# A change to a kernel

A Trainium2 kernel in Tile. Each change is traced through the code before it is run; then its result is given, and at the end why.

## The inputs

From the reference program:

~~~python
D_MODEL = 1024
BATCH = 1
SEQ = 128
DEPTH = 2
DEC_BATCH = 1
DEC_SEQ = 1024
PAST_LEN = 128
GRID_W = 64
N_MIXERS = 2
N_A = (DEPTH + 1) // 2
N_B = DEPTH // 2
HG_HEADS = 8
HG_DK = D_MODEL // HG_HEADS
HG_DV = D_MODEL // HG_HEADS
SCAN_CHUNK = 64
MIX_CHUNK = 128
ROWS_PER_CHUNK = MIX_CHUNK // GRID_W
CM_GROUPS = 8
CM_GROUP_W = D_MODEL // CM_GROUPS
D_FF = 4 * D_MODEL
N_MOD = 6
EPS = 1e-6
kernel_name = "hybrid_hgrn2_chunkmlp_diffusion_step"
_first_inputs = setup_inputs
_narrow_inputs = setup_inputs
~~~

The reference program's inputs, by name, type and shape:

~~~text
x_prompt: float32 [1, 128, 1024]
x_sample: float32 [1, 1024, 1024]
state_hgrn: float32 [1, 1, 2, 8, 128, 128]
c: float32 [1, 1024]
c_ctx: float32 [1024]
ada_w: float32 [2, 1024, 6144]
ada_b: float32 [2, 6144]
norm_mix_g: float32 [2, 1024]
norm_mlp_g: float32 [2, 1024]
mlp_w1: float32 [2, 1024, 4096]
mlp_w2: float32 [2, 4096, 1024]
hgrn_w_in: float32 [1, 1024, 5120]
hgrn_lb_logits: float32 [2, 2, 1024]
hgrn_onorm_g: float32 [1, 8, 128]
hgrn_w_out: float32 [1, 1024, 1024]
cm_w_in: float32 [1, 1024, 2048]
cm_ln_g: float32 [1, 1024]
cm_ln_b: float32 [1, 1024]
cm_w_s: float32 [1, 8, 128, 128]
cm_b_s: float32 [1, 8, 128]
cm_w_out: float32 [1, 1024, 1024]
final_norm_g: float32 [1024]
~~~

## The kernel

This version passes the check below. Parts that the changes do not touch are left out, as marked.

~~~python
from contextlib import ExitStack
import concourse.bass as bass
import concourse.tile as tile
from concourse import mybir
from concourse._compat import with_exitstack
F32 = mybir.dt.float32
F32R = mybir.dt.float32r
U8 = mybir.dt.uint8
AF = mybir.ActivationFunctionType
ALU = mybir.AluOpType
PSUM = bass.MemoryType.PSUM
EPS = 1e-6
T = 1152
NC = 9
TB = 384
NTB = 3
KD = 8
V_NORM_MIX = 0
V_NORM_MLP = 16
V_FINAL = 32
V_LN_G = 40
V_LN_B = 48
V_ONORM = 56
V_LOGIT = 64
V_COND = 96
V_ADA_B = 112
V_COLS = 208
def cut(t, off, dims):
    a = t[:]
    return bass.AP(a.tensor, a.offset + off, [list(a.ap[0])] + [list(d) for d in dims])
# ... lines 31 to 55 left out
):
    nc = tc.nc
    const = ctx.enter_context(tc.tile_pool(name="const", bufs=1))
    big = ctx.enter_context(tc.tile_pool(name="big", bufs=1))
    wpool = ctx.enter_context(tc.tile_pool(name="wpool", bufs=2))
    scr = ctx.enter_context(tc.tile_pool(name="scr", bufs=4))
    psum = ctx.enter_context(tc.tile_pool(name="psum", bufs=4, space=PSUM))
    vec_sb = const.tile([128, V_COLS], F32, name="vec_sb")
    nc.sync.dma_start(out=vec_sb, in_=vecs)
    id_sb = const.tile([128, 128], F32, name="id_sb")
    sel_sb = const.tile([128, 6], F32, name="sel_sb")
    pick = const.tile([128, 4], F32R, name="pick")
    mask_sb = const.tile([128, 5, 32], U8, name="mask_sb")
    ones_d = const.tile([128, 128], F32, name="ones_d")
    ones_h = const.tile([128, 128], F32, name="ones_h")
    eps_sb = const.tile([128, 1], F32, name="eps_sb")
    sc32 = const.tile([128, KD, 32], F32, name="sc32")
    sgc = const.tile([128, KD, 2], F32, name="sgc")
    mod = const.tile([128, 2, 48, 2], F32, name="mod")
    amod = const.tile([128, 4, KD, 2], F32, name="amod")
    lb = const.tile([128, 16], F32, name="lb")
    oml = const.tile([128, 16], F32, name="oml")
    lbm = const.tile([128, 16], F32, name="lbm")
# ... lines 79 to 86 left out
    def alloc_x():
        for k in range(KD):
            t = big.tile([128, T], F32, tag="X", name=f"x{k}", bufs=KD)
            xtiles[k] = t
    def ptile(name):
        return big.tile([128, TB], F32R, tag="P", name=name, bufs=48)
    def stile(name, n=TB):
        return scr.tile([128, n], F32, tag="s", name=name)
    def zps(name):
        return psum.tile([128, TB], F32, tag="z", name=name)
    def gps(name):
        return psum.tile([128, TB], F32, tag="g", name=name, bufs=3)
    def ranges(j):
        return [(0, 128, 0), (128, TB, 1)] if j == 0 else [(0, TB, 1)]
    def tbs(j):
        return slice(j * TB, (j + 1) * TB)
    specs = []
# ... lines 104 to 106 left out
    for part in range(2):
        for p in range(4):
            specs.append((w_out[part, p], [2, 4, 128], nc.vector if part == 0 else nc.gpsimd))
    def mlp_specs(l):
        for b in range(8):
            for n in range(4):
                specs.append((w1[l, 4 * b + n], [KD, 128], nc.gpsimd if b == 0 else nc.vector))
            for p in range(4):
                specs.append((w2[l, b, p], [2, 4, 128], nc.gpsimd if b == 7 else nc.vector))
# ... lines 116 to 124 left out
    wextra = []
    wrot = [0]
    raws = {}
    whl = {}
    wstate = {"load": 0, "split": 0, "use": 0}
    def w_load():
        i = wstate["load"]
        if i >= len(specs):
            return
        src, shape, _ = specs[i]
        raw = wpool.tile([128] + shape, F32, tag="raw", name="wraw", bufs=2)
        nc.sync.dma_start(out=raw, in_=src)
        raws[i] = raw
        wstate["load"] += 1
    def w_split():
        i = wstate["split"]
        if i >= len(specs):
            return
        if wstate["load"] <= i:
            w_load()
        _, shape, eng = specs[i]
        if wextra:
            wrot[0] = (wrot[0] + 1) % 4
            pool, sfx = (wextra[0], "x") if wrot[0] < 2 else (wpool, "")
        else:
            pool, sfx = wpool, ""
        raw = raws.pop(i)
        hi = pool.tile([128] + shape, F32R, tag="wh" + sfx, name="whi")
        lo = pool.tile([128] + shape, F32R, tag="wl" + sfx, name="wlo")
        nc.scalar.activation(hi, raw, AF.Copy)
        eng.tensor_tensor(out=lo, in0=raw, in1=hi.bitcast(F32), op=ALU.subtract)
        whl[i] = (hi, lo)
        wstate["split"] += 1
        while wstate["load"] < min(len(specs), wstate["split"] + (2 if wextra else 1)):
            w_load()
    def w_next():
        i = wstate["use"]
        wstate["use"] += 1
        while wstate["split"] <= i:
            w_split()
        return whl.pop(i)
    def w_ahead(depth=None):
        d = depth if depth is not None else (3 if wextra else 1)
        n = 0
        while wstate["split"] < wstate["use"] + d and n < 2:
            w_split()
            n += 1
    def mm3(ps, wh, wl, act, n, k0=0, k1=None):
        for k in range(k0, n if k1 is None else k1):
            ah, al = act(k)
            nc.tensor.matmul(ps, wh(k), ah, start=(k == 0), stop=False)
            nc.tensor.matmul(ps, wh(k), al, start=False, stop=False)
            nc.tensor.matmul(ps, wl(k), ah, start=False, stop=(k == n - 1))
    def mm_k(ps, w, act):
        mm3(ps, lambda k: w[0][:, k, :], lambda k: w[1][:, k, :], act, KD)
    def mm_p(ps, w, n2, act):
        mm3(ps, lambda k: w[0][:, n2, k, :], lambda k: w[1][:, n2, k, :], act, 4)
    def split(dst_h, dst_l, src, eng):
        nc.scalar.activation(dst_h, src, AF.Copy)
        eng.tensor_tensor(out=dst_l, in0=src, in1=dst_h.bitcast(F32), op=ALU.subtract)
    ada_pool = [wpool, "raw", 2]
    def ada_load(l, s, k0, per):
        pool, tag, bufs = ada_pool
        raw = pool.tile([128, per, 512], F32, tag=tag, name="adar", bufs=bufs)
        kp, k2 = divmod(k0, 2)
        nc.sync.dma_start(out=raw, in_=ada_w[s, kp, :, k2:k2 + per, :])
        return raw
    def ada_gen(slabs, depth=1, tag="n", per=2):
        todo = [(l, s, k0) for l, s in slabs for k0 in range(0, KD, per)]
        bufs = 1 if tag == "n" else 3
        ahead = [ada_load(*t, per) for t in todo[:depth]]
        ps = None
        for i, (l, s, k0) in enumerate(todo):
            yield
            if k0 == 0:
                ps = psum.tile([128, 512], F32, tag=tag, name="adaps", bufs=bufs)
            raw = ahead.pop(0)
            for k2 in range(per):
                kk = k0 + k2
                g = kk % 4
                nc.tensor.matmul(ps[32 * g:32 * g + 32, :], sc32[:, kk, :], raw[:, k2, :],
                                 start=(kk < 4), stop=(kk >= 4))
            if i + depth < len(todo):
                ahead.append(ada_load(*todo[i + depth], per))
            if k0 + per == KD:
                sbs = []
                for hf in range(2):
                    sb = stile("adas", 256)
                    nc.scalar.activation(sb, ps[:, hf * 256:(hf + 1) * 256], AF.Copy)
                    sbs.append(sb)
                yield
                pt = psum.tile([128, 4, 2], F32, tag=tag, name="adapt", bufs=bufs)
                for q in range(4):
                    nc.tensor.matmul(pt[:, q, :], sbs[q // 2][:, (q % 2) * 128:(q % 2 + 1) * 128], sel_sb[:, 0:2],
                                     start=True, stop=True)
                c0 = V_ADA_B + 48 * l + 4 * s
                nc.vector.tensor_tensor(out=mod[:, l, 4 * s:4 * s + 4, :], in0=pt,
                                        in1=vec_sb[:, c0:c0 + 4].unsqueeze(2).to_broadcast([128, 4, 2]), op=ALU.add)
    def ada_vec(l, s0, per, load, bc_tile, part):
        n = 48 - s0
        todo = [(qt, g) for qt in range(4) for g in range(n // per)]
        ahead = [load(*t) for t in todo[:2 // per or 1]]
        bc = None
        for i, (qt, g) in enumerate(todo):
            if g == 0:
                bc = bc_tile()
                for hf in range(2):
                    row = stile("row", 256)
                    nc.sync.dma_start(out=row, in_=crow[qt, hf].to_broadcast([128, 256]))
                    b = bc[:, hf * 256:(hf + 1) * 256]
                    yield
                    nc.scalar.activation(b, row, AF.Sigmoid)
                    nc.vector.tensor_tensor(out=b, in0=b, in1=row, op=ALU.mult)
            raw = ahead.pop(0)
            for p in range(per):
                if p % 2 == 0:
                    yield
                s = s0 + per * g + p
                for c in range(2):
                    acc = mod[:, l, s, c:c + 1] if qt == 0 else part[:, s - s0, c:c + 1]
                    junk = psum.tile([128, 256], F32, tag="g", name="junk", bufs=3)
                    nc.vector.scalar_tensor_tensor(out=junk, in0=raw[:, p], scalar=1.0,
                                                   in1=bc[:, c * 256:(c + 1) * 256],
                                                   op0=ALU.mult, op1=ALU.mult, accum_out=acc)
            j = i + (2 // per or 1)
            if j < len(todo):
                ahead.append(load(*todo[j]))
            if g == n // per - 1:
                c0 = V_ADA_B + 48 * l + s0
                add = part if qt else vec_sb[:, c0:c0 + n].unsqueeze(2).to_broadcast([128, n, 2])
                nc.vector.tensor_tensor(out=mod[:, l, s0:], in0=mod[:, l, s0:], in1=add, op=ALU.add)
    def ada_vec0():
        def load(qt, g):
            raw = wpool.tile([128, 4, 256], F32, tag="raw", name="adav", bufs=2)
            nc.sync.dma_start(out=raw, in_=ada_w0[qt, g])
            return raw
        def bc_tile():
            return psum.tile([128, 512], F32, tag="n", name="bc", bufs=1)
        return ada_vec(0, 16, 4, load, bc_tile, mod[:, 1, 16:, :])
    def ada_vec1(pool):
        part = pool.tile([128, 48, 2], F32, name="part")
        def load(qt, s):
            raw = pool.tile([128, 1, 256], F32, tag="ada", name="adav", bufs=2)
            nc.sync.dma_start(out=raw, in_=ada_w1[qt, s])
            return raw
        def bc_tile():
            return pool.tile([128, 512], F32, tag="bc", name="bc", bufs=1)
        return ada_vec(1, 0, 1, load, bc_tile, part)
    def make_a(i, k0=0, k1=KD):
        l, sub = divmod(i, 2)
        sc = mod[:, l, 24 * sub + 8 + k0:24 * sub + 8 + k1, :]
        g0 = (V_NORM_MIX if sub == 0 else V_NORM_MLP) + 8 * l
        g = vec_sb[:, g0 + k0:g0 + k1].unsqueeze(2).to_broadcast([128, k1 - k0, 2])
        nc.vector.scalar_tensor_tensor(out=amod[:, i, k0:k1], in0=sc, scalar=1.0, in1=g, op0=ALU.add, op1=ALU.mult)
    accs = {}
    sq_pool = [scr, "s", 4]
    def sq_step(j, k, eng=None):
        xs = xtiles[k][:, tbs(j)]
        if j not in accs:
            acc = scr.tile([128, TB], F32, tag="acc", name="acc", bufs=1)
            nc.scalar.activation(acc, xs, AF.Square)
            accs[j] = acc
        else:
            p, tag, n = sq_pool
            sq = p.tile([128, TB], F32, tag=tag, name="sq", bufs=n)
            nc.scalar.activation(sq, xs, AF.Square)
            (eng or (nc.vector if k == 7 else nc.gpsimd)).tensor_tensor(out=accs[j], in0=accs[j], in1=sq, op=ALU.add)
    rstds = {}
    def rms_fin(j, pool=None):
        ss = psum.tile([128, TB], F32, tag="n", name="ss", bufs=1)
        nc.tensor.matmul(ss, ones_d, accs.pop(j), start=True, stop=True)
        r = (pool or scr).tile([128, TB], F32, tag="rstd", name="rstd", bufs=1)
        nc.scalar.activation(r, ss, AF.Sqrt, bias=eps_sb[:, 0:1])
        nc.vector.reciprocal(r, r)
        rstds[j] = r
    H = {}
    def norm_a(i, j, k):
# ... lines 302 to 305 left out
        t = stile("nt")
        hh = ptile("hh")
        for a, b, c in ranges(j):
            sl = slice(j * TB + a, j * TB + b)
            av = amod[:, i, k, c:c + 1]
            bv = mod[:, l, 24 * sub + k, c:c + 1]
            nc.vector.scalar_tensor_tensor(out=t[:, a:b], in0=xtiles[k][:, sl], scalar=av, in1=r[:, a:b],
                                           op0=ALU.mult, op1=ALU.mult)
            nc.scalar.activation(hh[:, a:b], t[:, a:b], AF.Identity, bias=bv)
        return t, hh
    def norm_b(i, j, k, t, hh):
        l, sub = divmod(i, 2)
        hl = ptile("hl")
        for a, b, c in ranges(j):
            bv = mod[:, l, 24 * sub + k, c:c + 1]
            nc.vector.scalar_tensor_tensor(out=hl[:, a:b], in0=t[:, a:b], scalar=bv,
                                           in1=hh[:, a:b].bitcast(F32), op0=ALU.add, op1=ALU.subtract)
        H[k, j] = (hh, hl)
    def norm_gen(i, j, fin=True, k0=0, k1=KD):
        if fin:
# ... lines 326 to 328 left out
        for k in range(k0, k1):
            cur = norm_a(i, j, k)
            if last:
                norm_b(i, j, k - 1, *last)
                yield
            last = cur
        norm_b(i, j, k1 - 1, *last)
        yield
    def drain(g):
        for _ in g:
            pass
    def step(g):
        next(g, None)
    def hact(j):
        return lambda k: H[k, j]
    def resid(l, m, n, j, ps):
        for a, b, c in ranges(j):
            xs = xtiles[n][:, j * TB + a:j * TB + b]
            g = mod[:, l, 8 * m + n, c:c + 1]
            nc.vector.scalar_tensor_tensor(out=xs, in0=ps[:, a:b], scalar=g, in1=xs, op0=ALU.mult, op1=ALU.add)
    def qstep(queue):
        while queue:
            try:
                next(queue[0])
                return True
            except StopIteration:
                queue.pop(0)
        return False
    def qdrain(queue):
        while qstep(queue):
            pass
    def idle():
        return iter(())
    def first_groups(body, pend):
        ws = [w_next()]
        for j in range(NTB):
            for i in range(3):
                if j == 0 and i > 0:
                    ws.append(w_next())
                if i == 0 and j < 2:
                    while len(pend) > 2 - j:
                        qstep(pend)
                body(i, ws[i], j)
                if j == 2 and i > 0:
                    w_split()
                for _ in range(3):
                    qstep(pend)
                if j == 1 and i == 2:
                    qdrain(pend)
    def tail_groups(bodies, make_norm, per_step, lag, per_w):
        queue = []
        for j in range(NTB):
            for n, body in enumerate(bodies):
                if j and n == lag:
                    queue.append(make_norm(j - 1))
                body(j)
                for _ in range(per_step):
                    qstep(queue)
                if j == 0 and n == 0:
                    w_ahead()
                if j == NTB - 1 and n >= per_w and n % per_w == 0:
                    w_split()
        queue.append(make_norm(NTB - 1))
        return queue
    with tc.manual_schedule():
        l0 = vec_sb[:, V_LOGIT:V_LOGIT + 16]
        l1 = vec_sb[:, V_LOGIT + 16:V_LOGIT + 32]
        nc.vector.tensor_tensor(out=lbm, in0=l0, in1=l1, op=ALU.max)
        nc.vector.tensor_tensor(out=lb, in0=l0, in1=lbm, op=ALU.subtract)
        nc.vector.tensor_tensor(out=oml, in0=l1, in1=lbm, op=ALU.subtract)
        nc.scalar.activation(lb, lb, AF.Exp)
        nc.scalar.activation(oml, oml, AF.Exp)
        nc.vector.tensor_tensor(out=oml, in0=oml, in1=lb, op=ALU.add)
        nc.vector.reciprocal(lbm, oml)
        nc.vector.tensor_tensor(out=lb, in0=lb, in1=lbm, op=ALU.mult)
        nc.vector.tensor_scalar(out=oml, in0=lb, scalar1=-1.0, scalar2=1.0, op0=ALU.mult, op1=ALU.add)
        alloc_x()
        nc.sync.dma_start(out=sel_sb, in_=sel)
        nc.vector.tensor_copy(pick, sel_sb[:, 2:6])
        for k in range(KD):
            nc.sync.dma_start(out=xtiles[k][:, tbs(0)], in_=xT[k, :, tbs(0)])
        zp0 = {}
        with tc.tile_pool(name="start", bufs=14, reuse_waits="tile") as sp:
            ada_pool[:] = [sp, "ada", 14]
            def steps(g, n):
                for _ in range(n):
                    step(g)
            def loads(j):
                for k in range(KD):
                    nc.sync.dma_start(out=xtiles[k][:, tbs(j)], in_=xT[k, :, tbs(j)])
            def squares(j, eng):
                for k in range(KD):
                    sq_step(j, k, eng)
            ada = ada_gen([(0, 2), (0, 0)], depth=8, tag="g")
            step(ada)
            w_load()
            loads(1)
            ada2 = ada_gen([(0, 3), (0, 1)], depth=8, tag="g")
            step(ada2)
            w_load()
            nc.sync.dma_start(out=id_sb, in_=ident)
            loads(2)
            squares(0, nc.vector)
            rms_fin(0, sp)
            steps(ada, 10)
            make_a(0, 0, 4)
            w_split()
            w0 = w_next()
            drain(norm_gen(0, 0, False, 0, 4))
            squares(1, nc.vector)
            def z0_half(j, k0, k1):
                if j not in zp0:
                    zp0[j] = zps("zps")
                mm3(zp0[j], lambda k: w0[0][:, k, :], lambda k: w0[1][:, k, :], hact(j), KD, k0, k1)
            z0_half(0, 0, 4)
            steps(ada2, 5)
# ... lines 445 to 449 left out
            drain(ada2)
            ada_pool[:] = [wpool, "raw", 2]
            drain(norm_gen(0, 0, False, 4, 8))
            z0_half(0, 4, 8)
        for k, _ in enumerate(norm_gen(0, 1, False, 4, 8)):
            sq_step(2, 2 * k, nc.gpsimd)
            sq_step(2, 2 * k + 1, nc.gpsimd)
        def start_norms():
            for _ in range(10):
                yield
            for _ in norm_gen(0, 2):
                yield
            mk = stile("mk", 160)
            nc.sync.dma_start(out=mk, in_=masks)
            nc.vector.tensor_copy(mask_sb.rearrange("p l t -> p (l t)"), mk)
            yield
        pend0 = start_norms()
        OG = {}
        ogt = {}
        with tc.tile_pool(name="gla", bufs=1, reuse_waits="tile") as gla:
            def z_groups(h):
                st = {}
                def silu(dst):
                    def f(j, ps):
                        s = stile("sig")
                        nc.scalar.activation(s, ps, AF.Sigmoid)
                        nc.vector.tensor_tensor(out=dst[:, tbs(j)], in0=ps, in1=s, op=ALU.mult)
                    return f
                def vtok(vt):
                    def f(j, ps):
                        s = stile("vT")
                        nc.scalar.activation(s, ps, AF.Copy)
                        return lambda: vtr(vt, j, s)
                    return f
                def vtr(vt, j, s):
                    tp = gps("vtp")
                    for c in range(3):
                        nc.tensor.transpose(tp[:, c * 128:(c + 1) * 128], s[:, c * 128:(c + 1) * 128], id_sb)
                    nc.scalar.activation(vt[:, 3 * j:3 * j + 3, :], tp.rearrange("p (c v) -> p c v", v=128), AF.Copy)
                def gate(F, d):
                    def f(j, ps):
                        Fs = F[:, d, tbs(j)]
                        nc.scalar.activation(Fs, ps, AF.Sigmoid)
                        nc.gpsimd.tensor_scalar(out=Fs, in0=Fs, scalar1=oml[:, 8 * d + h:8 * d + h + 1],
                                                scalar2=lb[:, 8 * d + h:8 * d + h + 1], op0=ALU.mult, op1=ALU.add)
                    return f
                evs = {}
                def begin(sect):
                    w = w_next()
                    if sect == 4:
                        og = big.tile([128, T], F32, tag="X", name=f"og{h}", bufs=KD)
                        ogt[h] = og
                        st["og"] = og
                        ev = silu(og)
                    elif sect == 3:
                        st["v"] = gla.tile([128, NC, 128], F32, tag="vtok", name="vtok", bufs=2)
                        ev = vtok(st["v"])
                    elif sect == 0:
                        st["q"] = gla.tile([128, T], F32, tag="q", name="q")
                        ev = silu(st["q"])
                    else:
                        if sect == 1:
                            st["F"] = gla.tile([128, 2, T], F32, tag="F", name="F")
                        ev = gate(st["F"], sect - 1)
                    evs[sect] = (w, ev)
                if h == 0:
                    st["v"] = gla.tile([128, NC, 128], F32, tag="vtok", name="vtok", bufs=2)
                    evs[3] = (w0, vtok(st["v"]))
                    seq = [(3, 0), (0, 0), (3, 1), (0, 1), (3, 2), (0, 2)]
                    seq += [(sect, j) for sect in (1, 2, 4) for j in range(NTB)]
                else:
                    seq = [(sect, j) for sect in (4, 3, 0, 1, 2) for j in range(NTB)]
                post = None
                for sect, j in seq:
                    if sect not in evs:
                        begin(sect)
                    w, ev = evs[sect]
                    if h == 0 and sect == 3 and j < 2:
                        ps = zp0[j]
                        if j == 1:
                            z0_half(1, 4, 8)
                    else:
                        ps = zps("zps")
                        mm_k(ps, w, hact(j))
                    if post:
                        post()
                    post = ev(j, ps)
                    if (j == 0 and h + j + (sect in (1, 2, 4)) > 0) or (h == 0 and sect == 3 and j == 2):
                        w_ahead()
                    yield st
                if post:
                    post()
            order = [(0, 0), (1, 2), (0, 1), (1, 1), (0, 2), (1, 0)]
            def gla_gen(h, st):
                q, F, vt, og = st["q"], st["F"], st["v"], st["og"]
                K = gla.tile([128, 2, T], F32, tag="K", name="K")
                Q = gla.tile([128, 2, T], F32, tag="Q", name="Q")
                A = gla.tile([128, NC, 128], F32, tag="A", name="A")
                A32 = gla.tile([128, NC, 32], F32, tag="A32", name="A32")
                TT = gla.tile([128, T + T // 2], F32, tag="TT", name="TT")
                for j in range(NTB):
                    nc.gpsimd.tensor_scalar(out=K[:, :, tbs(j)], in0=F[:, :, tbs(j)], scalar1=-1.0, scalar2=1.0,
                                            op0=ALU.mult, op1=ALU.add)
                ks = gla.tile([128, T], F32, tag="km", name="ks", bufs=2)
                nc.vector.tensor_tensor(out=ks, in0=K[:, 0, :], in1=K[:, 1, :], op=ALU.add)
                nc.vector.tensor_tensor(out=Q[:, 0, :], in0=q, in1=F[:, 1, :], op=ALU.mult)
                nc.vector.tensor_tensor(out=Q[:, 1, :], in0=q, in1=F[:, 0, :], op=ALU.mult)
                def kmix(hh):
                    return cut(K, 0, [[2 * hh, T // (2 * hh)], [T + hh, 2], [1, hh]])
                def kview(km, hh):
                    return km.rearrange("p (b two i) -> p b two i", two=2, i=hh)
                def blocks(name, lhs, cs, m, rhs):
                    ps = psum.tile([128, len(cs), m], F32, tag="g", name=name, bufs=3)
                    for i, c in enumerate(cs):
                        for b in range(128 // m):
                            t0 = c * 128 + m * b
                            nc.tensor.matmul(ps[m * b:m * b + m, i, :], lhs[:, t0:t0 + m], rhs(c, b),
                                             start=True, stop=True)
                    return ps
                def spread(ps, cs, m):
                    for b in range(128 // m):
                        nc.scalar.activation(A[m * b:m * b + m, cs, m * (b ^ 1):m * (b ^ 1) + m],
                                             ps[m * b:m * b + m], AF.Copy)
                km = gla.tile([128, T], F32, tag="km", name="km", bufs=2)
                nc.scalar.activation(kview(km, 1), kmix(1), AF.Copy)
                yield
                yield
                ps = blocks("aps", ks, range(NC), 32, lambda c, b: q[:, c * 128 + 32 * b:c * 128 + 32 * b + 32])
                nc.scalar.activation(A32, ps, AF.Copy)
                yield
                Tcur, t0c = F, 0
                hh = 1
                for lev in range(7):
                    nb = T // (2 * hh)
                    n = T // hh
                    Tn, t0n = TT, (0 if lev % 2 == 0 else T)
                    if lev < 5:
                        pss = [blocks("lps", km, range(NC), 32, lambda c, b: cut(
                            Q, c * 128 + 32 * b, [[2 * hh, 16 // hh], [T + hh, 2], [1, hh]]))]
                    else:
                        pss = [blocks("lps", km, cs, hh, lambda c, b: Q[:, 1 - b % 2, c * 128 + hh * (b ^ 1):
                                                                        c * 128 + hh * (b ^ 1) + hh])
                               for cs in ([range(NC)] if lev == 5 else [range(5), range(5, NC)])]
                    nc.gpsimd.tensor_tensor(out=cut(Tn, t0n, [[1, n]]), in0=cut(Tcur, t0c, [[2, n]]),
                                            in1=cut(Tcur, t0c + 1, [[2, n]]), op=ALU.mult)
                    nc.vector.tensor_tensor(out=kmix(hh), in0=kview(km, hh),
                                            in1=cut(Tcur, t0c + 1, [[2, nb], [n - 1, 2], [0, hh]]), op=ALU.mult)
                    if lev < 6:
                        km = gla.tile([128, T], F32, tag="km", name="km", bufs=2)
                        nc.scalar.activation(kview(km, 2 * hh), kmix(2 * hh), AF.Copy)
                    q0 = cut(Q, 0, [[2 * hh, nb], [1, hh]])
                    q1 = cut(Q, T + hh, [[2 * hh, nb], [1, hh]])
                    nc.vector.tensor_tensor(out=q0, in0=q0, in1=cut(Tcur, t0c + n + 1, [[2, nb], [0, hh]]), op=ALU.mult)
                    nc.vector.tensor_tensor(out=q1, in0=q1, in1=cut(Tcur, t0c, [[2, nb], [0, hh]]), op=ALU.mult)
                    if lev < 5:
                        nc.vector.copy_predicated(A32, mask_sb[:, lev:lev + 1, :].to_broadcast([128, NC, 32]), pss[0])
                    elif lev == 5:
                        spread(pss[0], slice(0, NC), 32)
                        for b in range(4):
                            nc.scalar.activation(A[32 * b:32 * b + 32, :, 32 * b:32 * b + 32],
                                                 A32[32 * b:32 * b + 32], AF.Copy)
                    else:
                        spread(pss[0], slice(0, 5), 64)
                        spread(pss[1], slice(5, NC), 64)
                    Tcur, t0c = Tn, t0n
                    hh *= 2
                    yield
                S = []
                for d in range(2):
                    Sd = gla.tile([128, 8, 128], F32, tag="km", name=f"S{d}", bufs=2)
                    S.append(Sd)
                    nc.sync.dma_start(out=Sd[:, 0 if d == 0 else 7, :], in_=state[d, h])
                for part in range(2):
                    for d, j in order[3 * part:3 * part + 3]:
                        tp = gps("ktp")
                        for c in range(3):
                            t0 = (3 * j + c) * 128
                            nc.tensor.transpose(tp[:, c * 128:(c + 1) * 128], K[:, d, t0:t0 + 128], id_sb)
                        nc.scalar.activation(K[:, d, tbs(j)], tp, AF.Copy)
                    yield
                for part in range(2):
                    for d, j in order[3 * part:3 * part + 3]:
                        ups = gps("ups")
                        cs = [3 * j + c for c in range(3)]
# ... lines 634 to 650 left out
                def o_part(j):
                    ops = gps("ops")
                    for c in range(3):
# ... lines 654 to 657 left out
                        if ci > 0:
                            nc.tensor.matmul(o, S[0][:, ci - 1, :], Q[:, 1, tk], start=False, stop=False)
                            nc.tensor.matmul(o, S[1][:, ci - 1, :], Q[:, 0, tk], start=False, stop=True)
                    ogs = og[:, tbs(j)]
                    nc.scalar.activation(cut(TT, j * TB, [[1, TB]]), ops, AF.Square)
                    nc.vector.scalar_tensor_tensor(out=ogs, in0=ops, scalar=vec_sb[:, V_ONORM + h:V_ONORM + h + 1],
                                                   in1=ogs, op0=ALU.mult, op1=ALU.mult)
# ... lines 665 to 670 left out
                ss = psum.tile([128, n4], F32, tag="g", name="oss", bufs=3)
                for b in range(4):
                    nc.tensor.matmul(ss[32 * b:32 * b + 32], ones_h[:, 0:32], cut(TT, b * n4, [[1, n4]]),
                                     start=True, stop=True)
                r = stile("orstd", n4)
                nc.scalar.activation(r, ss, AF.Sqrt, bias=eps_sb[:, 0:1])
                nc.vector.reciprocal(r, r)
                rh = scr.tile([128, n4], F32R, tag="s", name="rh")
                rl = scr.tile([128, n4], F32R, tag="s", name="rl")
                split(rh, rl, r, nc.vector)
                yield
                yield
                for b in range(4):
                    rp = psum.tile([128, n4], F32, tag="g", name="orp", bufs=3)
                    lhs = pick[:, b:b + 1].to_broadcast([128, 128])
                    nc.tensor.matmul(rp, lhs, rh, start=True, stop=False)
                    nc.tensor.matmul(rp, lhs, rl, start=False, stop=True)
                    ogs = og[:, b * n4:(b + 1) * n4]
                    nc.vector.tensor_tensor(out=ogs, in0=ogs, in1=rp, op=ALU.mult)
                    if b % 2:
                        yield
            def split_og(h, j):
                oh = ptile("oh")
                ol = ptile("ol")
                split(oh, ol, ogt[h][:, tbs(j)], nc.gpsimd)
                OG[h, j] = (oh, ol)
            def out_group(part, w, np_, n2, j):
                ps = zps("wops")
                mm_p(ps, w, n2, lambda k: OG[4 * part + k, j])
                resid(0, 2, 2 * np_ + n2, j, ps)
            ada = ada_vec0()
            cur = idle()
            prev = idle()
            slot = 0
            for h in range(8):
                for st in z_groups(h):
                    step(prev)
                    step(cur)
                    if h > 0 and slot % 4 != 3:
                        step(ada)
                    if h == 0:
                        for _ in range(5):
                            step(pend0)
                    slot += 1
                drain(prev)
                prev, cur = cur, gla_gen(h, st)
                step(cur)
            drain(ada)
            make_a(1)
            for j in range(NTB):
                for h in range(4):
                    split_og(h, j)
            alloc_x()
            for k in range(4):
                nc.sync.dma_start(out=xtiles[k], in_=xT[k])
            for np_ in range(3):
                w = w_next()
                for n2 in range(2):
                    for j in range(NTB):
                        out_group(0, w, np_, n2, j)
                        if j == 0 and n2 == 0:
                            w_ahead()
                        step(prev)
                        step(cur)
                        if np_ == 1 and n2 == 0:
                            for h in range(4, 7):
                                split_og(h, j)
                            if j == 2:
                                for k in range(4, 7):
                                    nc.sync.dma_start(out=xtiles[k], in_=xT[k])
            drain(prev)
            drain(cur)
            for j in range(NTB):
                split_og(7, j)
            nc.sync.dma_start(out=xtiles[7], in_=xT[7])
        rest = ctx.enter_context(tc.tile_pool(name="rest", bufs=2, reuse_waits="tile"))
        wextra.append(rest)
        sq_pool[:] = [rest, "sq", 3]
        w = w_next()
        for n2 in range(2):
            for j in range(NTB):
                out_group(0, w, 3, n2, j)
                w_ahead()
        ws = {}
        def wo_body(np_, n2):
            def f(j):
                if np_ not in ws:
                    ws[np_] = w_next()
                out_group(1, ws[np_], np_, n2, j)
                sq_step(j, 2 * np_ + n2)
            return f
        pend = tail_groups([wo_body(p, n2) for p in range(4) for n2 in range(2)], lambda j: norm_gen(1, j), 1, 3, 2)
        def mlp(l, pend, make_norm, yp, ada):
            hid = {}
            def a_body(n, w, j):
                ps = zps("aps1")
                mm_k(ps, w, hact(j))
                rl = stile("rl")
                nc.scalar.activation(rl, ps, AF.Relu)
                sq = stile("sqh")
                nc.scalar.activation(sq, rl, AF.Square)
                hh = yp.tile([128, TB], F32R, tag="Y", name="hidh")
                hl = yp.tile([128, TB], F32R, tag="Y", name="hidl")
                split(hh, hl, sq, nc.vector)
                hid[n % 4, j] = (hh, hl)
            def b_body(w, np_, n2, j):
                ps = zps("bps")
                mm_p(ps, w, n2, lambda k: hid[k, j])
                resid(l, 5, 2 * np_ + n2, j, ps)
            step(ada)
            for blk in range(8):
                if blk == 0:
# ... lines 783 to 786 left out
                for n in todo:
                    w = w_next()
                    for j in range(NTB):
                        a_body(n, w, j)
                        if j == 0:
                            w_ahead()
                        step(ada)
                if blk < 7:
                    for np_ in range(4):
                        w = w_next()
                        for n2 in range(2):
                            for j in range(NTB):
                                b_body(w, np_, n2, j)
                                if j == 0 and n2 == 0:
                                    w_ahead()
                                step(ada)
                else:
                    ws = {}
                    def t_body(np_, n2):
                        def f(j):
                            if np_ not in ws:
                                ws[np_] = w_next()
                            b_body(ws[np_], np_, n2, j)
                            sq_step(j, 2 * np_ + n2)
                        return f
                    drain(ada)
                    if l == 0:
                        make_a(2)
                        make_a(3)
                    return tail_groups([t_body(p, n2) for p in range(4) for n2 in range(2)], make_norm, 1, 3, 2)
        with tc.tile_pool(name="y0", bufs=24, reuse_waits="tile") as yp:
            with tc.tile_pool(name="adap", bufs=1, reuse_waits="tile") as ap:
                pend = mlp(0, pend, lambda j: norm_gen(2, j), yp, ada_vec1(ap))
        def gmlp(gm, pend):
            v = gm.tile([128, NC, 1024], F32, name="v")
# ... lines 822 to 824 left out
            for half in range(2):
                ws = [w_next()]
                for c in range(NC):
                    j, o = divmod(c, 3)
                    ps = psum.tile([128, 512], F32, tag="z", name="vps")
                    for k in range(KD):
                        if len(ws) <= k // 2:
                            ws.append(w_next())
                        wh, wl = ws[k // 2]
                        ah = H[k, j][0][:, o * 128:(o + 1) * 128]
# ... lines 835 to 837 left out
                        nc.tensor.matmul(ps, al, wh[:, k % 2, :], start=False, stop=(k == KD - 1))
                        if c == NC - 1 and k % 2 == 1 and k < KD - 1:
                            w_split()
                    nc.scalar.activation(v[:, c, half * 512:(half + 1) * 512], ps, AF.Gelu_apprx_tanh)
                    if half == 0 and c < 6:
                        for _ in range(4):
                            qstep(pend)
# ... lines 845 to 847 left out
                        if c == 5:
                            qdrain(pend)
                    if half == 1 and o == 2:
                        ln(gm, v, j)
            return v
        def ln(gm, v, j):
            mv = gm.tile([128, 3, 2], F32, tag="mv", name="mv", bufs=1)
            for i in range(3):
                bs = gm.tile([128, 2, 6], F32, tag="bs", name="bs", bufs=1)
# ... lines 857 to 859 left out
            rs = gm.tile([128, 3], F32, tag="lnr", name="lnr", bufs=1)
# ... lines 861 to 867 left out
        def s_load(gm, g):
            wsg = gm.tile([128, 128], F32, tag="wsg", name="wsg", bufs=2)
            nc.sync.dma_start(out=wsg, in_=w_s[g])
            bsg = gm.tile([128, 128], F32, tag="bsg", name="bsg", bufs=2)
            nc.sync.dma_start(out=bsg, in_=b_s[g:g + 1, :].to_broadcast([128, 128]))
            sw[g] = (wsg, bsg)
        def gmlp2(gm, v):
            US = {}
            c3 = "p (c t) -> p c t"
            def spatial(g, j, u, wsg, bias):
                sp = gps("sps")
                for c in range(3):
                    nc.tensor.matmul(sp[:, c * 128:(c + 1) * 128], v[:, 3 * j + c, g * 128:(g + 1) * 128], wsg,
                                     start=True, stop=True)
                s = stile("s")
                nc.vector.scalar_tensor_tensor(out=s.rearrange(c3, t=128), in0=sp.rearrange(c3, t=128),
                                               scalar=vec_sb[:, V_LN_G + g:V_LN_G + g + 1],
                                               in1=bias.unsqueeze(1).to_broadcast([128, 3, 128]),
                                               op0=ALU.mult, op1=ALU.add)
                us = v[:, 3 * j:3 * j + 3, g * 128:(g + 1) * 128]
                nc.vector.tensor_tensor(out=us, in0=s.rearrange(c3, t=128), in1=u.rearrange(c3, t=128), op=ALU.mult)
            def us_split(g, j):
                uh = ptile("uh")
                ul = ptile("ul")
                src = v[:, 3 * j:3 * j + 3, g * 128:(g + 1) * 128]
                nc.scalar.activation(uh.rearrange(c3, t=128), src, AF.Copy)
                eng = nc.gpsimd if g % 4 == 3 else nc.vector
                eng.tensor_tensor(out=ul.rearrange(c3, t=128), in0=src, in1=uh.bitcast(F32).rearrange(c3, t=128),
                                  op=ALU.subtract)
                US[g, j] = (uh, ul)
            for g in range(8):
# ... lines 899 to 903 left out
                for j in range(NTB):
# ... lines 905 to 908 left out
                    if j == 0:
                        w_ahead()
                        rps = psum.tile([128, 128], F32, tag="g", name="rowsum", bufs=3)
# ... lines 912 to 918 left out
            def o_body(n, w, j):
                ps = zps("cops")
                mm_k(ps, w, lambda k: US[k, j])
                resid(1, 2, n, j, ps)
# ... lines 923 to 931 left out
            def t_body(i):
                def f(j):
                    if i not in ws:
                        ws[i] = w_next()
                    o_body(4 + i, ws[i], j)
                    if j > 0:
                        sq_step(j, i)
                    sq_step(j, 4 + i)
                return f
            return tail_groups([t_body(i) for i in range(4)], lambda j: norm_gen(3, j), 2, 1, 1)
        lnb = const.tile([128, KD], F32, name="lnb")
        nc.vector.tensor_scalar(out=lnb, in0=vec_sb[:, V_LN_B:V_LN_B + 8], scalar1=128.0, scalar2=None, op0=ALU.mult)
        with tc.tile_pool(name="gm", bufs=1, reuse_waits="tile") as gm:
            v = gmlp(gm, pend)
            pend = gmlp2(gm, v)
        def final_gen(j):
            rms_fin(j)
            yield
            r = rstds.pop(j)
            for k in range(KD):
                y = stile("y")
                nc.vector.scalar_tensor_tensor(out=y, in0=xtiles[k][:, tbs(j)],
                                               scalar=vec_sb[:, V_FINAL + k:V_FINAL + k + 1], in1=r,
                                               op0=ALU.mult, op1=ALU.mult)
                nc.sync.dma_start(out=yT[k, :, tbs(j)], in_=y)
                yield
        with tc.tile_pool(name="y1", bufs=24, reuse_waits="tile") as yp:
# ... lines 959 to 961 left out
    def f(a):
        return np.ascontiguousarray(a)
    def cols(a):
        return a.reshape(-1, 128).T
# ... lines 966 to 999 left out
_OUTS = [("yT", (KD, 128, T)), ("new_state", (2, 8, 128, 128))]
def kernel(**inputs):
# ... lines 1002 to 1006 left out
    args = [nc.dram_tensor(n, a.shape, mybir.dt.from_np(a.dtype), kind="ExternalInput").ap() for n, a in arrays.items()]
    for n, shape in _OUTS:
        args.append(nc.dram_tensor(n, shape, F32, kind="ExternalOutput").ap())
# ... lines 1010 to 1015 left out
~~~

## The check

Each version is built for the chip and then run in the instruction-level simulator with its race detector on. The run must end, and the outputs must be finite and agree with the reference within bounds. A version can fail by a data race, a semaphore race, a deadlock, NaN or inf, wrong values, a read of memory that it has not written, or a refusal by the build. The simulator fills memory that was never written with NaN and refuses most reads of bytes that still belong to an earlier tile. Tile gives a tile its slot at its first write; tiles of one tag take their slots in the order in which the code first writes them, while other ready work may be reordered; a deadlock over slots is found when the kernel is built.

## Change 1, to the kernel above

~~~diff
--- before.py
+++ after.py
@@ -220,7 +220,7 @@
                 c0 = V_ADA_B + 48 * l + 4 * s
                 nc.vector.tensor_tensor(out=mod[:, l, 4 * s:4 * s + 4, :], in0=pt,
                                         in1=vec_sb[:, c0:c0 + 4].unsqueeze(2).to_broadcast([128, 4, 2]), op=ALU.add)
-    def ada_vec(l, s0, per, load, bc_tile, part):
+    def ada_vec(l, s0, per, load, bc_tile, part, junk_tile):
         n = 48 - s0
         todo = [(qt, g) for qt in range(4) for g in range(n // per)]
         ahead = [load(*t) for t in todo[:2 // per or 1]]
@@ -242,8 +242,7 @@
                 s = s0 + per * g + p
                 for c in range(2):
                     acc = mod[:, l, s, c:c + 1] if qt == 0 else part[:, s - s0, c:c + 1]
-                    junk = psum.tile([128, 256], F32, tag="g", name="junk", bufs=3)
-                    nc.vector.scalar_tensor_tensor(out=junk, in0=raw[:, p], scalar=1.0,
+                    nc.vector.scalar_tensor_tensor(out=junk_tile(), in0=raw[:, p], scalar=1.0,
                                                    in1=bc[:, c * 256:(c + 1) * 256],
                                                    op0=ALU.mult, op1=ALU.mult, accum_out=acc)
             j = i + (2 // per or 1)
@@ -253,14 +252,14 @@
                 c0 = V_ADA_B + 48 * l + s0
                 add = part if qt else vec_sb[:, c0:c0 + n].unsqueeze(2).to_broadcast([128, n, 2])
                 nc.vector.tensor_tensor(out=mod[:, l, s0:], in0=mod[:, l, s0:], in1=add, op=ALU.add)
-    def ada_vec0():
+    def ada_vec0(junk_tile):
         def load(qt, g):
             raw = wpool.tile([128, 4, 256], F32, tag="raw", name="adav", bufs=2)
             nc.sync.dma_start(out=raw, in_=ada_w0[qt, g])
             return raw
         def bc_tile():
             return psum.tile([128, 512], F32, tag="n", name="bc", bufs=1)
-        return ada_vec(0, 16, 4, load, bc_tile, mod[:, 1, 16:, :])
+        return ada_vec(0, 16, 4, load, bc_tile, mod[:, 1, 16:, :], junk_tile)
     def ada_vec1(pool):
         part = pool.tile([128, 48, 2], F32, name="part")
         def load(qt, s):
@@ -269,7 +268,9 @@
             return raw
         def bc_tile():
             return pool.tile([128, 512], F32, tag="bc", name="bc", bufs=1)
-        return ada_vec(1, 0, 1, load, bc_tile, part)
+        def junk_tile():
+            return psum.tile([128, 256], F32, tag="g", name="junk", bufs=3)
+        return ada_vec(1, 0, 1, load, bc_tile, part, junk_tile)
     def make_a(i, k0=0, k1=KD):
         l, sub = divmod(i, 2)
         sc = mod[:, l, 24 * sub + 8 + k0:24 * sub + 8 + k1, :]
@@ -384,7 +385,7 @@
                 body(j)
                 for _ in range(per_step):
                     qstep(queue)
-                if j == 0 and n == 0:
+                if j == 0 and n < per_w:
                     w_ahead()
                 if j == NTB - 1 and n >= per_w and n % per_w == 0:
                     w_split()
@@ -546,6 +547,7 @@
                 Q = gla.tile([128, 2, T], F32, tag="Q", name="Q")
                 A = gla.tile([128, NC, 128], F32, tag="A", name="A")
                 A32 = gla.tile([128, NC, 32], F32, tag="A32", name="A32")
+                spare[:] = [cut(A, 0, [[1, 256]]), cut(A32, 0, [[1, 256]])]
                 TT = gla.tile([128, T + T // 2], F32, tag="TT", name="TT")
                 for j in range(NTB):
                     nc.gpsimd.tensor_scalar(out=K[:, :, tbs(j)], in0=F[:, :, tbs(j)], scalar1=-1.0, scalar2=1.0,
@@ -692,13 +694,14 @@
             def split_og(h, j):
                 oh = ptile("oh")
                 ol = ptile("ol")
-                split(oh, ol, ogt[h][:, tbs(j)], nc.gpsimd)
+                split(oh, ol, ogt[h][:, tbs(j)], nc.vector if h % 2 else nc.gpsimd)
                 OG[h, j] = (oh, ol)
             def out_group(part, w, np_, n2, j):
                 ps = zps("wops")
                 mm_p(ps, w, n2, lambda k: OG[4 * part + k, j])
                 resid(0, 2, 2 * np_ + n2, j, ps)
-            ada = ada_vec0()
+            spare = []
+            ada = ada_vec0(lambda: spare[0] if slot % 15 < 7 else spare[1])
             cur = idle()
             prev = idle()
             slot = 0
@@ -706,32 +709,35 @@
                 for st in z_groups(h):
                     step(prev)
                     step(cur)
-                    if h > 0 and slot % 4 != 3:
+                    if h > 0 and slot % 15 in (2, 3, 4, 5, 6, 9, 10, 11, 12, 13, 14):
                         step(ada)
                     if h == 0:
                         for _ in range(5):
                             step(pend0)
+                    if h == 7 and slot % 15 > 12:
+                        for hh in range(4):
+                            split_og(hh, slot % 15 - 13)
                     slot += 1
                 drain(prev)
                 prev, cur = cur, gla_gen(h, st)
                 step(cur)
             drain(ada)
             make_a(1)
-            for j in range(NTB):
-                for h in range(4):
-                    split_og(h, j)
+            for h in range(4):
+                split_og(h, 2)
             alloc_x()
             for k in range(4):
                 nc.sync.dma_start(out=xtiles[k], in_=xT[k])
-            for np_ in range(3):
+            for np_ in range(4):
                 w = w_next()
-                for n2 in range(2):
+                for n2 in range(2 if np_ < 3 else 1):
                     for j in range(NTB):
                         out_group(0, w, np_, n2, j)
                         if j == 0 and n2 == 0:
                             w_ahead()
                         step(prev)
-                        step(cur)
+                        if j < 2 or n2 == 0 or np_ == 2:
+                            step(cur)
                         if np_ == 1 and n2 == 0:
                             for h in range(4, 7):
                                 split_og(h, j)
@@ -745,12 +751,11 @@
             nc.sync.dma_start(out=xtiles[7], in_=xT[7])
         rest = ctx.enter_context(tc.tile_pool(name="rest", bufs=2, reuse_waits="tile"))
         wextra.append(rest)
+        wrot[0] = 3
         sq_pool[:] = [rest, "sq", 3]
-        w = w_next()
-        for n2 in range(2):
-            for j in range(NTB):
-                out_group(0, w, 3, n2, j)
-                w_ahead()
+        for j in range(NTB):
+            out_group(0, w, 3, 1, j)
+            w_ahead()
         ws = {}
         def wo_body(np_, n2):
             def f(j):
~~~

### Trace

1. The diff, in order.
- `ada_vec` gets a parameter `junk_tile`; the unused elementwise output of `scalar_tensor_tensor` goes to `junk_tile()` instead of a PSUM tile of tag "g".
- `ada_vec0(junk_tile)` forwards it; `ada_vec1` defines its own, with the old PSUM tile.
- `tail_groups`: `w_ahead()` at j = 0 for `n < per_w`, before only n = 0.
- `gla_gen`: `spare[:]` gets 256-element views of `A` and `A32`.
- `split_og`: VectorE for odd h, GpSimd for even h.
- Head loop: `ada` steps at slots 2–6 and 9–14 of 15; `split_og` of heads 0–3 for j = 0, 1 moves into head 7 (tag "P", 48 slots).
- Output loop: np_ = 3, n2 = 0 moves in; `step(cur)` is conditional.
- `wrot[0] = 3`; the later block keeps only n2 = 1.

2. Names and operands. `spare` and `slot` are closure variables, both assigned before the first `step(ada)` at h = 1. `split_og` is defined above the loop. The loop variable `hh` is local again in `gla_gen`, `norm_a` and `a_body`, so nothing captures it. `A` has 9·128 = 1152 floats per partition and `A32` has 288, so 256 fit. The output is F32 in SBUF, with `raw` in SBUF and `bc` in PSUM: one PSUM input, which the Trainium skill's PSUM page allows for VectorE.

3. Is `spare` filled before use? `ada` steps only for h > 0. After head 0, `step(cur)` runs `gla_gen(0)` to its first yield, past `spare[:] = ...`. Every later head refreshes it the same way. Filled.

4. How many steps does `ada` need? n = 32, per = 4 gives 32 items of 2 yields, plus 4·2 row yields: 72 yields, 73 steps. Seven heads of 11 steps give 77. After head 6 it is at 66; head 7 reaches step 73 at slot 10. `drain(ada)` does nothing, so no junk write falls at slot 120 % 15 = 0, and `make_a(1)` sees finished `mod`.

5. Does junk in `A` destroy live data? `gla_gen` steps: the first one (after the head) ends at `km`; slot 0 is empty; slot 1 writes `A32`; slots 2 to 8 run lev 0 to 6. `A` is first written by `spread(pss[0], slice(0, NC), 32)` at lev 5, slot 7. Junk goes to `A` while `slot % 15 < 7`, that is slots 2–6, after `step(cur)`. Slots 7 and 8 have no `ada` step. Does lev 5/6 cover the junk? The 32-wide neighbours, the 32-wide diagonal blocks and the 64-wide off-diagonal blocks cover all 128 columns of each c on every partition. Junk is fully overwritten, and Tile orders the VectorE write before the ScalarE one.

6. And `A32`? It is live from slot 1 through the lev 5 copies into `A` at slot 7. Junk lands there at slots 9–14. The next generation's `A32` is a new tile, written at slot 1 of the next head, after that junk. No printed line reads `A32` after lev 5.

7. `A` has one slot, and its first write moves from slot 7 to slot 2 of the head where the previous generation runs as `prev`. Are that generation's reads of `A` already issued? Printed yields of `gla_gen`: segments 1–3, levels 4–10, transposes 11–12. Segment 16 falls at slot 14 as `cur`, segment 17 at slot 0 as `prev`. The yields of the update part and the calls of `o_part` are in lines left out (634–650, 654–657, 665–670). With two yields for the two update parts and one per `o_part`, the last read is segment 17, slot 0. There is margin: `step(prev)` precedes `step(ada)`, so a read up to segment 19, slot 2, is still earlier. Nothing printed puts it later.

8. Tag "s" has 4 slots and `row` now waits over other gaps. Row loads fall at steps 1, 19, 37, 55: head 1 slot 2, head 2 slot 11, head 4 slot 5, head 5 slot 14. The last is the tight one: row 0 lives from head 5 slot 14 to head 6 slot 2, while `prev` allocates `orstd`, `rh`, `rl`. On the count of step 7 that is slot 1, in section 4, whose `sig` dies at once: 1 + 3 = 4 slots. At slot 3, `rh`, `rl`, row 1 and `vT` make 4 again, and row 1 is consumed in that slot. It fits. At head 4, row 1 spans slots 6 to 9 beside short-lived `sig` tiles; that has ample room.

9. Tag "raw" (2 slots) holds weights and `adav`. Outside `wextra`, weights stay one ahead and `ada` one ahead, and each new load follows in program order the last reads of the tile it replaces. Different interleaving leaves at most two outstanding.

10. Early `split_og`: 24 H pairs fill the 48 "P" slots. In head 7 the order of sections is 4, 3, 0, 1, 2, so slot 12 is the last use of H[k, 0], slot 13 of H[k, 1], slot 14 of H[k, 2]. At slot 13 (j = 0) 8 tiles are needed and 32 are dead; at slot 14 all are dead. Heads 0–3 were finished by the `drain(prev)` calls through head 5, so `ogt[0..3]` hold final data. (h 0–3, j = 2) follows before `alloc_x` and the DMAs into `xtiles[0..3]`. Allocation order equals the old one: j 0, 1, 2 with heads 0–3 each.

11. np_ = 3, n2 = 0 adds into `xtiles[6]`, loaded at np_ = 1, j = 2, after `split_og(6, j)`. `xtiles[7]` is touched only by `out_group(0, w, 3, 1, j)`, after its DMA. `w` still names np_ = 3. The conditional `step(cur)` gives 5 + 5 + 6 + 3 = 19 steps against 18, and `drain(cur)` ends the rest before `split_og(7, j)`.

12. Weight slots. Let a be the index of np_ = 0. At loop end use = a+4 and split = a+5, with a+3 and a+4 in `wpool`. First `w_ahead` after `wrot[0] = 3`: a+5 (wrot 0) and a+6 (wrot 1) go to `rest`. In the tail, n = 0: a+7 (wrot 2) goes to `wpool` in a+3's slot, whose last matmul is earlier. At j = 2: n = 2 puts a+8 in a+4's slot (last used n = 1); n = 4 puts a+9 in a+5's (n = 3); n = 6 puts a+10 in a+6's (n = 5). Each reuse follows its last reader. Afterwards the pairs are as before with the two pools exchanged, both with 2 slots.

13. The extra `w_ahead` at n = 1 with per_w = 2: after n = 0 split already equals use + 3, in the first tail (a+8 against a+5) and in `mlp`'s, so it does nothing. per_w = 1 is unchanged.

14. VectorE in `split_og` writes an F32R tile from two SBUF inputs at partition 0, the form `split(hh, hl, sq, nc.vector)` already uses. ScalarE writes `oh` first, and Tile orders the read.

15. Weighing: no fault follows from the printed lines. The riskiest new access is the first junk write to `A` at slot 2, closed by `spread` at lev 5 after it and, as far as the printed yields show, by the `o_part` reads of `prev` before it. A slot deadlock there is the residual risk, resting on yields left out. The forecast is a pass.

Verdict before the run: it passes the check (chance of passing: 87 in 100).

### Result

The version passed the check.

## Why change 1 passed

A near version deadlocked:

~~~text
DeadlockException: Deadlock detected!
Tile whi_8986 (needed by I-8988, InstActivation from kernel.py::154) is waiting for a slot of tag 'wh' of pool 'wpool' (bufs=2); all of that tag's slots are held by whi_8845, whi_8935.
Tile wraw_8990 (needed by I-8991, InstDMACopy from kernel.py::136) is waiting for a slot of tag 'raw' of pool 'wpool' (bufs=2); all of that tag's slots are held by wraw_8933, wraw_8939.
If the tiles on a line above must be live at the same time, raise bufs= for their tag or give some of them another tag.
  line 1014, in kernel: with tile.TileContext(nc) as tc:
~~~

From that version to this one:

~~~diff
--- before.py
+++ after.py
@@ -386,5 +386,5 @@
                 for _ in range(per_step):
                     qstep(queue)
-                if j == 0 and n < 2:
+                if j == 0 and n < per_w:
                     w_ahead()
                 if j == NTB - 1 and n >= per_w and n % per_w == 0:
@@ -752,4 +752,5 @@
         rest = ctx.enter_context(tc.tile_pool(name="rest", bufs=2, reuse_waits="tile"))
         wextra.append(rest)
+        wrot[0] = 3
         sq_pool[:] = [rest, "sq", 3]
         for j in range(NTB):
~~~

The easiest place to break was the weight-slot rotation. In the first tail `wo_body` keeps all four entries of `ws` across every j, so a+4 to a+7 (a = the weights of np_ = 0) must be live together, two per pool. Moving `out_group(0, w, 3, 0, j)` before `rest` opens means a+4 is already split into `wpool`. `wrot[0] = 3` then sends a+5 and a+6 to `rest` and a+7 to `wpool`, in the slot of a+3, which is finished by then.

The near version lacks that line, so the rotation starts from 0: a+5 goes to `rest`, a+6 and a+7 to `wpool`. The message fits: `whi_8845` is likely a+4, `whi_8935` a+6 and `whi_8986` a+7. Between a+6's split (ending at 8940) and 8986 lie 45 ids, exactly two out groups of 14, one of 15 and the first `sq_step`'s 2. a+4 is needed until j = 2, which needs a+7 at j = 0 first. `wraw_8990` waits behind it.

Before the change a+4 was split after `rest` opened: a+4 and a+7 in `rest`, a+5 and a+6 in `wpool`. The rule (weights live together must fit their tag's slots) comes from the code and the message. The build stops, so nothing reaches a chip.

The trace in hindsight. The forecast was right. Step 12 decided it: it placed a+5 and a+6 in `rest`, a+7 in `wpool`, and set each later reuse after its last reader, which recounts correctly. It did not say that a wrong start of `wrot` puts three of the tail's four weights in `wpool`, and step 15 named the junk write to `A` as the riskiest access instead.

The counts recomputed hold: 72 yields and 73 steps, row loads at steps 1, 19, 37, 55, and 19 calls of `step(cur)` against 18.

Step 7, and the tile counts of step 8 that build on it, rested on left-out lines of `gla_gen`. The pass settles those doubts for the build and simulator only.

To carry over. When a change moves a weight's split across the point where a second pool joins a rotation, assign each following tile to its pool by hand. Check that the tiles one loop keeps live together fit each pool's slots.
